# Decoder layer: sparse attention, gated delta-rule heads, and gated feed-forward network

A Trainium2 kernel in Tile, and a series of changes to it. Each change is traced through the code, then its result is given.

Weights stream from HBM as [128, 16, 128] units through three `wraw` slots; ScalarE rounds each half unit to float32r and VectorE forms the remainder, so every product with a weight unit is three TensorE matmuls over high and low parts. The first six units are interleaved by rows of x and run by `gemms_by_rows` into six PSUM accumulators, and later units run through `gemm` or `gemms`. Most other work is Python generators in `Background`: `tick(EV)` and `tick(PE)` stand around the matmuls of each half, all posts whose phase matches run, and so do matching generators among the first five non-post entries. Under `manual_schedule` the code's order is the issue order, Tile derives the semaphores, and the 272-column tiles that `R` makes share the 58 slots of `rows`.

## The inputs

The reference program's inputs, by name, type and shape:

~~~text
x: float32 [1, 256, 2048]
meta_tokens: float32 [16, 2048]
mix_pre_g: float32 [1, 2048]
w_in: float32 [1, 2048, 21200]
gdn_conv_w: float32 [1, 4, 8192]
gdn_a_log: float32 [1, 32]
gdn_dt_bias: float32 [1, 32]
gdn_norm_g: float32 [1, 128]
w_branch_gdn: float32 [1, 4096, 2048]
w_branch_att: float32 [1, 2048, 2048]
w_out: float32 [1, 2048, 2048]
mix_post_g: float32 [1, 2048]
ffn_pre_g: float32 [1, 2048]
w_up: float32 [1, 2048, 12288]
ffn_conv_w: float32 [1, 3, 12288]
ffn_conv_b: float32 [1, 12288]
w_down: float32 [1, 6144, 2048]
ffn_post_g: float32 [1, 2048]
~~~

## The kernel

This version passes the check below. Parts that the changes do not touch are left out, as marked.

~~~python
import math
from contextlib import ExitStack
import numpy as np
import concourse.bass as bass
from concourse import mybir
F = mybir.dt.float32
FR = mybir.dt.float32r
AF = mybir.ActivationFunctionType
OP = mybir.AluOpType
AX = mybir.AxisListType
P = 128
L = 272
Q0 = 14
NQ = L - Q0
D = 2048
KT = D // P
DH = 128
NEG = -1e30
TAKEN = -3.0e38
FIRST = 3.0e38
TOPK = min(256, L // 4)
LNEXP = "natural_log_exp_and_others"
_C = dict(gq=0, gk=2048, gv=4096, gz=8192, gb=12288, ga=12320, aq=12352, ak=14400, av=14656,
          iq=14912, ik=16960, iw=17088, gate_gdn=17104, gate_att=19152)
def _w_in_units():
    a = [("misc", 0), ("ik", 0), ("ak", 0), ("ak", 1), ("av", 0), ("av", 1)]
    a += [("iq", h) for h in range(16)] + [("aq", h) for h in range(16)]
    kq = lambda lo: [(n, h) for h in range(lo, lo + 8) for n in ("gk", "gq")]
    vz = lambda lo: [(n, h + e) for h in range(lo, lo + 16, 2) for n in ("gv", "gz") for e in (0, 1)]
    gates = [(n, c) for n in ("gate_att", "gate_gdn") for c in range(16)]
    return a + kq(0) + gates[:10] + vz(0) + kq(8) + gates[10:22] + vz(16) + gates[22:]
W_IN = _w_in_units()
def _ffn_units():
    a = []
    for t in range(3):
        for i in range(16):
            a += [("ug", 16 * t + i), ("uv", 16 * t + i)]
            if t and i == 1:
                a += [("down", (t - 1, c)) for c in range(16)]
    return a + [("down", (2, c)) for c in range(16)]
UNITS = W_IN + [("batt", c) for c in range(16)] + [("bgdn", (c, h)) for c in range(16) for h in range(2)]
UNITS += [("wout", c) for c in range(16)] + _ffn_units()
GROUPS = {UNITS.index(("batt", 0)): 2, UNITS.index(("wout", 0)): 2, UNITS.index(("ug", 0)): 2}
ROWS_N = 6
_K, _nk = {}, 0
for _n, _w in (("ident", 128), ("suf", 128), ("bd", 128), ("bd16", 8), ("rc", L), ("rs", L), ("sp", 16), ("lnd", 1)):
    _K[_n] = slice(_nk, _nk + _w)
    _nk += _w
_M, _nm = {}, 0
for _n, _w in (("mix_pre", 16), ("mix_post", 16), ("ffn_pre", 16), ("ffn_post", 16), ("gconv", 256),
# ... lines 51 to 71 left out
class Stream:
    RAW, HI, LO = 3, 5, 4
    def __init__(self, tc, ctx, w):
        self.nc, self.w = tc.nc, w
        self.order, u = [], 0
        while u < len(UNITS):
            us = range(u, u + GROUPS.get(u, 1))
            self.order += [(v, h) for h in range(2) for v in us]
            u += len(us)
        self.n = len(self.order)
        self.raw = ctx.enter_context(tc.tile_pool(name="wraw", bufs=self.RAW))
        self.hi_p = ctx.enter_context(tc.tile_pool(name="whi", bufs=self.HI))
        self.lo_p = ctx.enter_context(tc.tile_pool(name="wlo", bufs=self.LO))
        self.t, self.h, self.p = {}, {}, {}
        self.loaded = self.rounded = self.made = 0
    def load(self, upto):
        while self.loaded < min(upto, len(UNITS)):
            u = self.loaded
            self.t[u] = self.raw.tile([P, KT, P], F, name="wraw", tag="wraw")
            self.nc.sync.dma_start(out=self.t[u], in_=self.w[u])
            self.loaded += 1
    def load_rows(self, u, a, b):
        if not a:
            self.t[u] = self.raw.tile([P, KT, P], F, name="wraw", tag="wraw")
            self.loaded += 1
        self.nc.sync.dma_start(out=self.t[u][:, a:b, :], in_=self.w[u, :, a:b, :])
    def split_rows(self, s, a, b):
        if not a:
            self.p[s] = [p.tile([P, 8, P], FR, name=n, tag=n) for p, n in ((self.hi_p, "whi"), (self.lo_p, "wlo"))]
            self.rounded += 1
            self.made += 1
        hi, lo = (t[:, a:b, :] for t in self.p[s])
        src = self.part(s)[:, a:b, :]
        self.nc.scalar.activation(hi, src, AF.Copy)
        self.nc.vector.tensor_tensor(out=lo, in0=src, in1=hi.bitcast(F), op=OP.subtract)
    def part(self, s):
        u, h = self.order[s]
        return self.t[u][:, 8 * h:8 * h + 8, :]
    def round(self, upto):
        while self.rounded < min(upto, self.n):
            s = self.rounded
            self.h[s] = self.hi_p.tile([P, 8, P], FR, name="whi", tag="whi")
            self.nc.scalar.activation(self.h[s], self.part(s), AF.Copy)
            self.rounded += 1
    def rest(self, upto):
        while self.made < min(upto, self.n):
            s = self.made
            hi = self.h.pop(s)
            lo = self.lo_p.tile([P, 8, P], FR, name="wlo", tag="wlo")
            self.nc.vector.tensor_tensor(out=lo, in0=self.part(s), in1=hi.bitcast(F), op=OP.subtract)
            self.p[s] = (hi, lo)
            u, h = self.order[s]
            self.made += 1
            if h:
                del self.t[u]
                self.load(self.loaded + 1)
    def at(self, s):
        self.round(s + self.HI)
        self.rest(s + self.LO)
EV, PE = 0, 1
class Background:
    def __init__(self, most):
        self.q, self.most = [], most
    def add(self, g, phase=EV, post=False):
        self.q.append([g, phase, post])
    def tick(self, phase):
        n = 0
        for e in list(self.q):
            n += not e[2]
            if e[1] == phase and (e[2] or n <= self.most):
                try:
                    e[1] = next(e[0])
                except StopIteration:
                    self.q.remove(e)
    def flush(self):
        while any(e[2] for e in self.q):
            for e in [e for e in self.q if e[2]]:
                try:
                    e[1] = next(e[0])
                except StopIteration:
                    self.q.remove(e)
    def drain(self):
        while self.q:
            self.tick(EV)
            self.tick(PE)
def build(tc, x, w, cst, prm, out):
    nc = tc.nc
    with ExitStack() as ctx:
        ctx.enter_context(tc.manual_schedule())
        pool = lambda c, n, b, **k: c.enter_context(tc.tile_pool(name=n, bufs=b, **k))
# ... lines 162 to 165 left out
        S = Stream(tc, ctx, w)
        rows = pool(ctx, "rows", 58)
        def R(name, dt=F):
            return rows.tile([P, L], dt, name=name, tag="r")
        def BP(name="bp"):
            return psb.tile([P, 512], F, name=name, tag="bp")
        def MM(o, l, r, start=True, stop=True):
            nc.tensor.matmul(o, lhsT=l, rhs=r, start=start, stop=stop)
        def TT(o, a, b, op, eng=None):
            (eng or nc.vector).tensor_tensor(out=o, in0=a, in1=b, op=op)
        def STT(o, a, s, b, op0, op1):
            nc.vector.scalar_tensor_tensor(out=o, in0=a, scalar=s, in1=b, op0=op0, op1=op1)
        def TS(o, a, s1, s2, op0, op1=None, eng=None):
            e = eng or nc.vector
            if op1 is None:
                e.tensor_scalar(out=o, in0=a, scalar1=s1, scalar2=None, op0=op0)
            else:
                e.tensor_scalar(out=o, in0=a, scalar1=s1, scalar2=s2, op0=op0, op1=op1)
        def ACT(o, a, f=AF.Copy, **k):
            nc.scalar.activation(o, a, f, **k)
        def split_row(hi, lo, src, g=None):
            if g is None:
                ACT(hi, src)
                TT(lo, src, hi.bitcast(F), OP.subtract)
            else:
                ACT(hi, src, scale=g)
                STT(lo, src, g, hi.bitcast(F), OP.mult, OP.subtract)
        kc = const.tile([P, _nk], F, name="kc")
        pm = const.tile([P, _nm], F, name="pm")
        K = lambda n: kc[:, _K[n]]
        M = lambda n: pm[:, _M[n]]
        ident = K("ident")
        g0 = const.tile([P, KT], F, name="g0")
        ones = const.tile([P, P], F, name="ones")
        nc.vector.memset(ones, 1.0)
        eps = const.tile([P, 1], F, name="eps")
        nc.vector.memset(eps, 1e-6)
        ones_r = const.tile([P, P], FR, name="oner")
        nc.scalar.preload_act_table_set(LNEXP)
        ACT(ones_r, ones)
        start = ExitStack()
        sp_ = pool(start, "start", 1)
        xa = sp_.tile([P, KT, L], F, name="xa")
        nc.scalar.dma_start(out=g0, in_=prm[:, _M["mix_pre"]])
        def load_x(a, b):
            nc.sync.dma_start(out=xa[:, a:b, :], in_=x[:, a:b, :])
        load_x(0, 1)
        S.load_rows(0, 0, 4)
        S.load_rows(0, 4, 8)
        load_x(1, 2)
        S.load_rows(0, 8, 16)
        load_x(2, 4)
        S.load_rows(1, 0, 8)
        load_x(4, 6)
        S.load_rows(1, 8, 16)
        load_x(6, 8)
        S.load_rows(2, 0, 8)
        load_x(8, 10)
        S.load_rows(2, 8, 16)
        load_x(10, 12)
        load_x(12, 16)
        nc.sync.dma_start(out=kc, in_=cst)
        nc.sync.dma_start(out=pm, in_=prm)
        def total(acc, c, sq, eng, first=None):
            if c == 0 if first is None else first:
                eng.tensor_copy(out=acc, in_=sq)
            else:
                TT(acc, acc, sq, OP.add, eng)
        def split(s, n):
            hi, lo = R("sqh", FR), R("sql", FR)
            ACT(hi[:, :n], s[:, :n])
            TT(lo[:, :n], s[:, :n], hi[:, :n].bitcast(F), OP.subtract)
            return hi[:, :n], lo[:, :n]
        def sums(p, parts):
            for i, a in enumerate(parts):
                MM(p, ones_r, a, start=i == 0, stop=i == 1)
        def rstd(o, parts, n, N):
            p = BP()
            for i, ss in enumerate(parts):
                MM(p[:, :N], ones, ss[:, :N], start=i == 0, stop=i == len(parts) - 1)
            ACT(o, p[:, :N], AF.Ln, scale=1.0 / n, bias=eps)
            ACT(o, o, AF.Exp, scale=-0.5)
        bg = Background(5)
        done = set()
        free = {}
        def until(*what):
            while not done.issuperset(what):
                yield EV
        def take(**n):
            while any(free.get(k, 0) >= v for k, v in n.items()):
                yield EV
            for k in n:
                free[k] = free.get(k, 0) + 1
        def give(*ks):
            for k in ks:
                free[k] -= 1
        step = [0]
        def gemm(post, hi, lo, t0, n, acc=None, first=True, last=True, m=P, mid=None):
            p = acc if acc is not None else psg.tile([P, 512], F, name="acc", tag="acc")
            for h in range(2):
                s = step[0]
                bg.tick(EV)
                S.at(s)
                wh, wl = S.p.pop(s)
                for k in range(8):
                    a, b = hi[8 * h + k][:, t0:t0 + n], lo[8 * h + k][:, t0:t0 + n]
                    MM(p[:m, :n], wh[:, k, :m], a, start=first and h + k == 0, stop=False)
                    MM(p[:m, :n], wh[:, k, :m], b, start=False, stop=False)
                    MM(p[:m, :n], wl[:, k, :m], a, start=False, stop=last and h == 1 and k == 7)
                step[0] += 1
                bg.tick(PE)
                del a, b
                if mid and not h:
                    mid()
            if post is not None:
                bg.add(post(p), EV, True)
            return p
        def gemms(posts, hi, lo, t0, n, ms=(P, P)):
            ps = [psg.tile([P, 512], F, name="acc", tag="acc") for _ in ms]
            every = range(len(ms))
            for h, turn in [(0, every)] + ([(1, every)] if len(ms) == 2 else [(1, [g]) for g in every]):
                bg.tick(EV)
                S.at(step[0])
                ws = [(*S.p.pop(step[0] + j), ps[g], ms[g]) for j, g in enumerate(turn)]
                for k in range(8):
                    a, b = hi[8 * h + k][:, t0:t0 + n], lo[8 * h + k][:, t0:t0 + n]
                    for wh, wl, p, m in ws:
                        MM(p[:m, :n], wh[:, k, :m], a, start=h + k == 0, stop=False)
                        MM(p[:m, :n], wl[:, k, :m], a, start=False, stop=False)
                    for wh, wl, p, m in ws:
                        MM(p[:m, :n], wh[:, k, :m], b, start=False, stop=h == 1 and k == 7)
                step[0] += len(turn)
                del ws, wh, wl
                S.at(step[0] - 1)
                bg.tick(PE)
            for f, p in zip(posts or (), ps):
                bg.add(f(p), EV, True)
            return ps
        def gemms_by_rows(ps, hi, lo, n, before, after, ahead=None):
            g = len(ps)
            for j in range(2 * g):
                bg.tick(EV)
                before((8 * j + 23) // g)
                if ahead is None:
                    S.at(step[0])
                else:
                    S.round(step[0] + ahead + 1)
                    S.rest(step[0] + ahead + 1)
                wh, wl = S.p.pop(step[0])
                for k in range(8 * j // g, (8 * j + 7) // g + 1):
                    run = [i for i in range(8) if (8 * j + i) // g == k]
                    for i in run:
                        p = ps[(8 * j + i) % g][:, :n]
                        MM(p, wh[:, i], hi[k][:, :n], start=k == 0, stop=False)
                        MM(p, wl[:, i], hi[k][:, :n], start=False, stop=False)
                    for i in run:
                        MM(ps[(8 * j + i) % g][:, :n], wh[:, i], lo[k][:, :n], start=False, stop=k == KT - 1)
                step[0] += 1
                del wh, wl
                bg.tick(PE)
                after(8 * j // g)
        xh, xl = [], []
        r0 = R("r0")
        squared_x = [0]
        def x_made(upto):
            while len(xh) <= min(upto, KT - 1):
                k, h, l = len(xh), R("xh", FR), R("xl", FR)
                split_row(h, l, xa[:, k, :], g0[:, k:k + 1])
                xh.append(h)
                xl.append(l)
        def x_summed(upto):
            while squared_x[0] <= min(upto, KT - 1):
                k, sq = squared_x[0], R("sq")
                ACT(sq, xa[:, k, :], AF.Square)
                total(r0, k, sq, nc.vector)
                squared_x[0] += 1
        x_made(0)
        S.split_rows(0, 0, 4)
        S.split_rows(0, 4, 8)
        x_made(1)
        S.round(2)
        S.rest(2)
        first = [psg.tile([P, 512], F, name="acc", tag="acc") for _ in range(3)] + [BP() for _ in range(3)]
        gemms_by_rows(first, xh, xl, L, x_made, x_summed, ahead=2)
        x_summed(KT)
        start.close()
        spill = dict(
            ao=dram.tile([16, P, NQ], F, name="s_ao"), ga=dram.tile([16, P, NQ], F, name="s_ga"),
            gg=dram.tile([16, P, NQ], F, name="s_gg"), o=dram.tile([32, P, NQ], F, name="s_o"),
        )
        g_dram = dram.tile([32, L], F, name="g_dram")
        b_dram = dram.tile([32, L], F, name="b_dram")
        gp_dram = dram.tile([2, 16, 256], F, name="gp_dram")
        bp_dram = dram.tile([2, 16, 256], F, name="bp_dram")
# ... lines 360 to 366 left out
        tok = const.tile([P, 2, 32], F, name="btok")
        ntok = const.tile([P, 2, 32], F, name="nbtok")
        ng = const.tile([P, 3, 32], F, name="ng")
        iwt = const.tile([P, 2, 16], F, name="iwt")
        gtok = aw.tile([P, 32], F, name="gtok")
        def post_misc(p):
            s32, s64 = slice(0, 32), slice(32, 64)
            a, e = R("sa"), R("se")
            ea = aw.tile([P, 1], F, name="ea")
            onesr = R("onesr")
            nc.gpsimd.memset(onesr[s64, :144], 1.0)
            t = R("sm")
            TT(t[0:80], p[0:80, :L], r0[0:80], OP.mult)
            p = t
            ACT(mrow[s32], p[s32, :L], AF.Exp, scale=-1.0)
# ... lines 382 to 390 left out
            for a0, a1 in ((0, 128), (128, L)):
                nc.vector.tensor_tensor_scan(out=grow[s64, a0:a1], data0=onesr[s64, :a1 - a0],
                                             data1=mrow[s64, a0:a1], initial=0.0, op0=OP.mult, op1=OP.add)
            nc.sync.dma_start(out=g_dram, in_=grow[s64])
            for d in range(2):
                nc.sync.dma_start(out=gp_dram[d], in_=grow[32 + d:64:2, 0:256])
            TS(mrow[s32], mrow[s32], 1.0, None, OP.add)
            nc.vector.reciprocal(out=mrow[s32], in_=mrow[s32])
            nc.sync.dma_start(out=b_dram, in_=mrow[s32])
            for d in range(2):
                nc.sync.dma_start(out=bp_dram[d], in_=mrow[d:32:2, 0:256])
            bg.add(gen_misc())
        def gen_misc():
            yield EV
            yield PE
            p = BP()
            for i, a0 in enumerate((0, 128)):
                nc.tensor.transpose(p[:, 80 * i:80 * i + 80], mrow[0:80, a0:a0 + 128], ident[0:80, 0:80])
            q = p[:, 240:]
            for i, a0 in enumerate((16, 144)):
                nc.tensor.transpose(q[:, 80 * i:80 * i + 80], mrow[0:80, a0:a0 + 128], ident[0:80, 0:80])
            for i, a0 in enumerate((0, 128)):
                nc.tensor.transpose(q[:, 160 + 32 * i:192 + 32 * i], grow[32:64, a0:a0 + 128], ident[32:64, 32:64])
            yield EV
            pv = p[:, :160].rearrange("p (t c) -> p t c", t=2)
            ACT(tok, pv[:, :, 0:32])
            ACT(ntok, pv[:, :, 0:32], scale=-1.0)
            ACT(gtok, p[:, 32:64])
            ACT(iwt, q[:, :160].rearrange("p (t c) -> p t c", t=2)[:, :, 64:80])
            ACT(ng[:, 0, :], q[:, 160:192], scale=-1.0)
            ACT(ng[:, 2, :], q[:, 192:224], scale=-1.0)
            yield PE
            r = BP()
            MM(r[:, :32], K("suf"), gtok)
            yield EV
            ACT(ng[:, 1, :], r[:, :32])
            done.add("misc")
        swap = list(range(16, 32)) + list(range(16))
        def rope(dst, p, t0, n):
            sl = slice(0, 32)
            t1 = aw.tile([32, L], F, name="ro1", tag="ro1", bufs=3)
            t2 = aw.tile([32, L], F, name="ro2", tag="ro2", bufs=3)
            TT(dst[:, :n], p[:, :n], r0[:, t0:t0 + n], OP.mult)
            nc.vector.stream_shuffle(out=t2[:, :n], in_=dst[sl, :n], mask=swap)
            TT(t1[:, :n], dst[sl, :n], K("rc")[sl, t0:t0 + n], OP.mult, nc.gpsimd)
            yield EV
            TT(t2[:, :n], t2[:, :n], K("rs")[sl, t0:t0 + n], OP.mult, nc.gpsimd)
            TT(dst[sl, :n], t1[:, :n], t2[:, :n], OP.add, nc.gpsimd)
        vt = aw.tile([P, 2, 2, P], F, name="vt")
        vm = aw.tile([P, 2, P], F, name="vm")
        nc.gpsimd.memset(vm, 0.0)
        qsp = aw.tile([P, 16, 2], F, name="qsp")
        kr, aqr = {}, {}
        score = aw.tile([P, 424], F, name="score")
        SA, SB = slice(0, 144), slice(148, 420)
        nc.vector.memset(score[:, 144:148], FIRST)
        nc.vector.memset(score[:, 420:424], FIRST)
        madd = aw.tile([P, 416], F, name="madd")
        def post_k(name):
            def f(p):
                kr[name] = R("kr" + name)
                yield from rope(kr[name], p, 0, L)
                done.add(name)
            return f
        def post_av(g):
            def f(p):
                r = R("avr")
                TT(r, p[:, :L], r0, OP.mult)
                def gen():
                    t = BP()
                    for i, a0 in enumerate((16, 144, 0)):
                        nc.tensor.transpose(t[:, 128 * i:128 * i + 128], r[:, a0:a0 + 128], ident)
                    yield EV
                    ACT(vt[:, g], t[:, :256].rearrange("p (t c) -> p t c", t=2))
                    ACT(vm[:16, g], t[:16, 256:384])
                    done.add(("av", g))
                bg.add(gen(), PE)
                return
                yield
            return f
        def post_iq(h):
            def f(p):
                r = R("iqr")
                yield from rope(r, p, 16, 256)
                def gen():
                    yield from until("misc", "ik")
                    yield PE
                    q = BP()
                    MM(q[:, 0:144], r[:, 0:128], kr["ik"][:, 0:144])
                    MM(q[:, 144:416], r[:, 128:256], kr["ik"][:, 0:272])
                    yield EV
                    t = aw.tile([P, 416], F, name="relu", tag="s_a", bufs=3)
                    ACT(t, q[:, :416], AF.Relu)
                    yield EV
                    for i, (sl, a0, a1) in enumerate(((SA, 0, 144), (SB, 144, 416))):
                        c = iwt[:, i, h:h + 1]
                        if h == 0:
                            TS(score[:, sl], t[:, a0:a1], c, None, OP.mult)
                        else:
                            STT(score[:, sl], t[:, a0:a1], c, score[:, sl], OP.mult, OP.add)
                    if h == 15:
                        bg.add(gen_topk())
                bg.add(gen())
            return f
        def gen_topk():
# ... lines 496 to 499 left out
            m8 = aw.tile([P, 2, 8], F, name="m8")
# ... lines 501 to 512 left out
        psp = aw.tile([16, 2, 16], F, name="psp")
        ptsp = aw.tile([P, 2, 16], F, name="ptsp")
        nc.gpsimd.memset(ptsp, 0.0)
        def post_aq(h):
            def f(p):
                r = aqr[h] = R("aqr")
                yield from rope(r, p, Q0, NQ)
                nc.gpsimd.tensor_copy(out=qsp[:, h, :], in_=r[:, 0:2])
                if h == 15:
                    bg.add(gen_first())
                    for hh in range(16):
                        bg.add(gen_att(hh))
            return f
        SC = DH ** -0.5
        def gen_first():
# ... lines 528 to 532 left out
            s = aw.tile([16, 2, 16], F, name="s_f")
            m = aw.tile([16, 4], F, name="m_f")
# ... lines 535 to 552 left out
        def gen_att(h):
# ... lines 554 to 563 left out
            s = aw.tile([P, 416], F, name="s_a", tag="s_a", bufs=3)
            mx = aw.tile([P, 4], F, name="mx", tag="mx", bufs=3)
# ... lines 566 to 582 left out
            pt = aw.tile([P, 384], F, name="pt", tag="pt", bufs=3)
# ... lines 584 to 590 left out
            pt3 = aw.tile([P, NQ], F, name="pt3", tag="pt3", bufs=3)
# ... lines 592 to 603 left out
        ckk = inv.tile([P, 8, 2, 32], F, name="ckk")
        kq3 = inv.tile([P, 8, 2, 16], F, name="kq3")
        ktl = inv.tile([P, 2, 8, 16], F, name="ktl")
        kk_dram = dram.tile([8, 2, 4, 32, 32], F, name="kk_dram")
        k3_dram = dram.tile([8, 16, 16], F, name="k3_dram")
        t_dram = [dram.tile([16, 2, 4, 32, 32], F, name=f"t_dram{b}") for b in range(2)]
        u_dram = [dram.tile([16, 2, 4, 32, 32], F, name=f"u_dram{b}") for b in range(2)]
        q3_dram = dram.tile([8, 16, 16], F, name="q3_dram")
        w3_dram = [dram.tile([16, 16, 16], F, name=f"w3_dram{b}") for b in range(2)]
        wq_dram = [dram.tile([16, 16, 16], F, name=f"wq_dram{b}") for b in range(2)]
# ... lines 614 to 627 left out
        def post_gk(h):
            def f(p):
                raw["k", h] = R("kraw")
                yield from conv4(raw["k", h], p, 16 + h, L, 0)
            return f
        def post_gq(h):
            def f(p):
                raw["q", h] = R("qraw")
                yield from conv4(raw["q", h], p, h, NQ, 4)
                if h % 2:
                    yield EV
                    for hh in (h - 1, h):
                        ACT(raw["k", hh], raw["k", hh], AF.Silu)
                        ACT(raw["q", hh][:, :NQ], raw["q", hh][:, :NQ], AF.Silu)
                    nc.scalar.preload_act_table_set(LNEXP)
                    for hh in (h - 1, h):
                        bg.add(gen_kq(hh))
                    if h % 8 == 7:
                        bg.add(gen_inv(h // 8))
            return f
        def gen_kq(h):
# ... lines 649 to 669 left out
            kq[h] = kqp.tile([P, 2, 416], F, name="kq", tag="kq")
# ... lines 671 to 694 left out
        def gen_inv(b):
            hs = slice(16 * b, 16 * b + 16)
            lm = inv.tile([P, 32, 32], F, name="lm", tag="lm")
            pr = inv.tile([P, 32, 32], F, name="pr", tag="pr")
            tm = inv.tile([P, 32, 32], F, name="tm", tag="tm")
            gb = inv.tile([P, 32], F, name="gb", tag="gb")
            nb = inv.tile([P, 32], F, name="nb", tag="nb")
            l3, p3, x3, q3 = (R(n)[:16, :256].rearrange("p (a b) -> p a b", a=16) for n in ("l3", "p3", "x3", "q3"))
            g3 = inv.tile([16, 2, 17], F, name="g3", tag="g3")
# ... lines 704 to 708 left out
            w3[b] = const.tile([P, 16, 16], F, name=f"w3_{b}")
# ... lines 710 to 731 left out
            ei = inv.tile([16, 16], F, name="ei", tag="ei")
# ... lines 733 to 797 left out
            qs[b] = const.tile([P, 2, 8, 2, 16], F, name=f"qs_{b}")
# ... lines 799 to 805 left out
        def open_heads():
            gw.append(pool(heads, "gw", 1))
        def W(name, shape, bufs):
            return gw[0].tile(shape, F, name=name, tag=name, bufs=bufs)
        def post_gv(h):
            def f(p):
                raw["v", h] = R("vraw")
                yield from conv4(raw["v", h], p, 32 + h, L, 0)
            return f
        def post_gz(h):
            def f(p):
                raw["z", h] = R("zraw")
                TT(raw["z", h][:, :NQ], p[:, :NQ], r0[:, Q0:], OP.mult)
                if h % 2:
                    yield EV
                    for hh in (h - 1, h):
                        ACT(raw["v", hh], raw["v", hh], AF.Silu)
                        ACT(raw["z", hh][:, :NQ], raw["z", hh][:, :NQ], AF.Silu)
                    nc.scalar.preload_act_table_set(LNEXP)
                    bg.add(gen_pair(h - 1))
            return f
        def gen_pair(h):
            b, e2 = h // 16, h % 16 // 2
            hs = slice(h, h + 2)
            yield from until(("inv", b))
            yield from take(early=1)
            v, z, c = [raw.pop(("v", h + e)) for e in range(2)], [raw.pop(("z", h + e)) for e in range(2)], kq[h // 2]
            by = lambda t, i: t[:, i, hs][:, :, None]
            g = [R("grow_h") for _ in range(2)]
            for e in range(2):
                gsrc = g_dram[h + e:h + e + 1, :]
                nc.sync.dma_start(out=g[e], in_=bass.AP(tensor=gsrc.tensor, offset=gsrc.offset, ap=[[0, P], [1, L]]))
            cu = W("cu", [P, 2, 2, 2, 32], 1)
            for i, s in enumerate((u_dram[b], t_dram[b])):
                for e in range(2):
                    nc.sync.dma_start(out=cu[:, i, e], in_=s[8 * e + e2].rearrange("t b j i -> (b j) t i"))
            for _ in range(4 if e2 < 1 else 1):
                yield EV
            yield from take(late=2)
            dc = W("dc", [P, 2, 416], 1)
            for e in range(2):
                for i, (a0, n, c0) in enumerate(((0, 128, 0), (128, 144, 128), (128, 144, 272))):
                    TS(dc[:, e, c0:c0 + n], g[e][:, a0:a0 + n], ng[:, i, h + e:h + e + 1], 0.0, OP.add, OP.min, nc.gpsimd)
            del g
            yield EV
            ACT(dc, dc, AF.Exp)
            u = W("u", [P, 2, 2, P], 2)
            sh = [P, 4, 4, 32]
            TT(u.rearrange("p e t (n c) -> p (e t) n c", n=4),
               cu[:, 0].rearrange("p e t c -> p (e t) c")[:, :, None, :].to_broadcast(sh),
               K("bd").rearrange("p (n c) -> p n c", n=4)[:, None, :, :].to_broadcast(sh), OP.mult, nc.gpsimd)
            yield PE
            t, t3 = BP(), BP()
            for e in range(2):
                for i in range(2):
                    nc.tensor.transpose(t[:, 256 * e + 128 * i:256 * e + 128 * i + 128], v[e][:, 128 * i:128 * i + 128], ident)
                nc.tensor.transpose(t3[:, 128 * e:128 * e + 128], v[e][:, 144:272], ident)
            del v
            yield EV
            for c0 in (0, 272):
# ... lines 866 to 872 left out
            yield EV
            yield EV
            nn, na = W("nn", [P, 2, 416], 2), W("na", [P, 2, 402], 2)
            TT(nn, c[:, 0:1, :].to_broadcast([P, 2, 416]), dc, OP.mult)
            TT(na, c[:, 1:2, 14:].to_broadcast([P, 2, 402]), dc[:, :, 14:], OP.mult, nc.gpsimd)
            sec = lambda e, i: nn[:, e, 272 * i:272 * i + 128]
            blocks = [(slice(a, a + 32), slice(a + 32, a + 64)) for a in (0, 64)]
            four = lambda p, r: p[r, :128].rearrange("p (e t c) -> p e t c", e=2, t=2)
            yield PE
            p = BP()
            for e in range(2):
                for i in range(2):
                    for sa, sb in blocks:
# ... lines 886 to 892 left out
            for i in range(2):
                nc.gpsimd.memset(nn[64:128, :, 272 * i + 64:272 * i + 128], 0.0)
            yield PE
            p = BP()
            for e in range(2):
                for i in range(2):
                    for sa, sb in blocks:
                        MM(p[sa, 64 * e + 32 * i:64 * e + 32 * i + 32], z32[sb, e, i, :], cu[sb, 0, e, i, :])
            for e in range(2):
                for i in range(2):
                    x = 242 + 144 * i
                    STT(na[:, e, x:x + 16], qs[b][:, i, e2, e, :], dc[:, e, 255 + 144 * i:256 + 144 * i], na[:, e, x:x + 16],
                        OP.mult, OP.add)
            yield EV
            for sa, sb in blocks:
                nc.vector.tensor_copy(out=u[sa, :, :, sb], in_=four(p, sa))
            del cu, z32, dc
            two = lambda p, r=slice(0, P): p[r, :256].rearrange("p (e c) -> p e c", e=2)
            for i in range(2):
                yield PE
# ... lines 913 to 958 left out
            for p, a in zip(ps, parts):
                sums(p[:, :NQ], a)
            del parts, a
            yield EV
            for p, s in zip(ps, ss):
                ACT(s[:, :NQ], p[:, :NQ], AF.Ln, scale=1.0 / DH, bias=eps)
                ACT(s[:, :NQ], s[:, :NQ], AF.Exp, scale=-0.5)
            yield EV
            for e, (o, s) in enumerate(zip(os_, ss)):
                TT(o[:, :NQ], o[:, :NQ], s[:, :NQ], OP.mult)
                STT(o[:, :NQ], o[:, :NQ], M("gn"), z[e][:, :NQ], OP.mult, OP.mult)
                nc.sync.dma_start(out=spill["o"][h + e], in_=o[:, :NQ])
                done.add(("head", h + e))
        def post_gate(name):
            def at(c):
                def f(p):
                    r = R("gate")
                    TT(r[:, :NQ], p[:, :NQ], r0[:, Q0:], OP.mult)
                    nc.sync.dma_start(out=spill[name][c], in_=r[:, :NQ])
                    return
                    yield
                return f
            return at
        pools2 = []
        def R2(name, dt=F):
            return pools2[0].tile([P, L], dt, name=name, tag="r2")
        def reload(src, r=None):
            t = (r or R)("back")
            nc.sync.dma_start(out=t[:, :NQ], in_=src)
            return t
        posts = dict(ak=lambda g: post_k(f"ak{g}"), av=post_av,
                     iq=post_iq, aq=post_aq, gk=post_gk, gq=post_gq, gv=post_gv, gz=post_gz,
                     gate_att=post_gate("ga"), gate_gdn=post_gate("gg"))
        span = dict(iq=(16, 256), aq=(Q0, NQ), gq=(Q0 - 4, NQ + 4), gz=(Q0, NQ), gate_att=(Q0, NQ), gate_gdn=(Q0, NQ))
        first += [gemm(None, xh, xl, *span["iq"], acc=BP(), mid=lambda: rstd(r0, [r0], D, L))]
        def later(g):
            yield EV
            yield from g
        for f, p in zip([post_misc, post_k("ik")] + [posts[n](c) for n, c in W_IN[2:]], first):
            bg.add(later(f(p)) if p is first[ROWS_N] else f(p), EV, True)
        del first, p
        for name, c in W_IN[ROWS_N + 1:]:
            if not gw and done.issuperset(("att", h) for h in range(16)):
                att.close()
                open_heads()
            t0, n = span.get(name, (0, L))
            if (name, c) == W_IN[-3]:
                back = [reload(spill["ao"][k]) for k in range(8)]
            if (name, c) == W_IN[-1]:
                break
            gemm(posts[name](c), xh, xl, t0, n)
        assert gw
        ah, al = [], []
        def split_att(h):
            for k in range(8 * h, 8 * h + 8):
                xh[k] = xl[k] = None
                h_, l_ = R("ah", FR), R("al", FR)
                split_row(h_[:, :NQ], l_[:, :NQ], back.pop(0)[:, :NQ])
                ah.append(h_)
                al.append(l_)
        def mid():
            split_att(0)
            back.extend(reload(spill["ao"][k]) for k in range(8, 16))
        gemm(posts[name](c), xh, xl, t0, n, mid=mid)
        split_att(1)
        bg.flush()
        oh, ol = [None] * 32, [None] * 32
        def gen_osplit():
            t = {}
            for k in range(0, 36, 2):
                for j in (k, k + 1):
                    if j % 4 == 3:
                        yield EV
                    if j < 32:
                        t[j] = reload(spill["o"][j])
                for j in (k - 4, k - 3):
                    if j >= 0:
                        h_, l_ = oh[j], ol[j] = (R2 if j < 32 else R)("oh", FR), (R2 if j < 32 else R)("ol", FR)
                        split_row(h_[:, :NQ], l_[:, :NQ], t.pop(j)[:, :NQ])
                yield EV
        gates = {}
        cols = [(n, c) for n in ("ga", "gg") for c in range(16)]
        def gate_load(i):
            for n, c in cols[i:i + 4]:
                gates[n, c] = reload(spill[n][c])
        def gate_make(i):
            for n, c in cols[i:i + 4]:
                r = gates[n, c]
                ACT(r[:, :NQ], r[:, :NQ], AF.Sigmoid)
            nc.scalar.preload_act_table_set(LNEXP)
        def gate_ahead(i):
            if i % 4 == 2:
                gate_load(i + 2)
            if i % 4 == 0:
                gate_make(i)
        mg, mh, ml = {}, [], []
        def post_batt(c):
            def f(p):
                mg[c] = R("mg")
                TT(mg[c][:, :NQ], p[:, :NQ], gates.pop(("ga", c))[:, :NQ], OP.mult)
                return
                yield
            return f
        def post_bgdn(c):
            def f(p):
                t, m = gates.pop(("gg", c)), mg.pop(c)
                TT(t[:, :NQ], p[:, :NQ], t[:, :NQ], OP.mult)
                TT(m[:, :NQ], m[:, :NQ], t[:, :NQ], OP.add)
                h_, l_ = R("mh", FR), R("ml", FR)
                mh.append(h_)
                ml.append(l_)
                yield EV
                ACT(h_[:, :NQ], m[:, :NQ])
                yield EV
                TT(l_[:, :NQ], m[:, :NQ], h_[:, :NQ].bitcast(F), OP.subtract)
# ... lines 1074 to 1099 left out
            def f(p):
                m, s = R2("m"), R2("sq")
                ACT(s[:, :NQ], p[:, :NQ], AF.Square)
                ACT(m[:, :NQ], p[:, :NQ], scale=M("mix_post")[:, c:c + 1])
                if c == 15:
                    sums_m.append(s)
                else:
                    total(ssm[:, :NQ], c, s[:, :NQ], nc.vector if c > 12 else nc.gpsimd)
                mrows.append(m)
                return
                yield
# ... lines 1111 to 1121 left out
        def mixed(k):
            m = mrows[k]
            TT(m[:, :NQ], m[:, :NQ], ssm[:, :NQ], OP.mult, nc.gpsimd if k > 2 else nc.vector)
            TT(h2[k][:, :NQ], m[:, :NQ], h2[k][:, :NQ], OP.add)
# ... lines 1126 to 1142 left out
        NS = 256
        def post_up(name, c):
            def f(p):
                j = c + (0 if name == "ug" else 48)
                t, y = R("t_up"), R("y_up")
                cw = lambda i: M("fconv")[:, 3 * j + i:3 * j + i + 1]
                TT(t[:, :NQ], p[:, :NQ], ss2[:, :NQ], OP.mult)
                TS(y[:, :NS], t[:, 2:258], cw(2), M("fb")[:, j:j + 1], OP.mult, OP.add)
                STT(y[:, :NS], t[:, 1:257], cw(1), y[:, :NS], OP.mult, OP.add)
                STT(y[:, :NS], t[:, 0:256], cw(0), y[:, :NS], OP.mult, OP.add)
                yield EV
                if name == "ug":
                    ACT(y[:, :NS], y[:, :NS], AF.Silu)
                    half[c] = y
                else:
                    g = half.pop(c)
                    TT(y[:, :NS], y[:, :NS], g[:, :NS], OP.mult)
                    yield EV
                    h_, l_ = acth[c], actl[c] = R2("acth", FR), R2("actl", FR)
                    ACT(h_[:, :NS], y[:, :NS])
                    yield EV
                    TT(l_[:, :NS], y[:, :NS], h_[:, :NS].bitcast(F), OP.subtract)
# ... lines 1165 to 1169 left out
            def f(p):
                if t == 0:
                    acc[c] = (R2 if c > 1 else R)("acc")
                    ACT(acc[c][:, :NS], p[:, :NS])
                else:
                    TT(acc[c][:, :NS], p[:, :NS], acc[c][:, :NS], OP.add)
                if t == 2:
                    s = R("sq3")
                    ACT(s[:, :NS], acc[c][:, :NS], AF.Square)
                    ACT(acc[c][:, :NS], acc[c][:, :NS], scale=M("ffn_post")[:, c:c + 1])
                    if c == 15:
                        sums_3.append(s)
                    else:
                        total(ss3[:, :NS], c, s[:, :NS], nc.vector if c > 12 else nc.gpsimd)
                return
                yield
# ... lines 1186 to 1205 left out
        def scaled(c, e):
            TT(acc[c][:, :NS], acc[c][:, :NS], ss3[:, :NS], OP.mult, e)
        def added(c, e):
            TT(acc[c][:, :NS], acc[c][:, :NS], h2[c][:, 2:258], OP.add, e)
            (nc.scalar if c % 2 else nc.sync).dma_start(out=out[c], in_=acc[c][:, :NS])
        for i in range(0, 18, 3):
            a, b = [c for c in (i, i + 1) if c < 16], [c for c in (i + 2,) if c < 16]
            for c in a + b:
                scaled(c, nc.gpsimd if c in b else nc.vector)
            for c in a + b:
                added(c, nc.gpsimd if c in b else nc.vector)
_INS = ["x", "w", "cst", "prm"]
def _pack(i):
    f = lambda n: np.ascontiguousarray(np.asarray(i[n]))
    h = np.concatenate([f("meta_tokens"), f("x")[0]], axis=0)
    x = np.ascontiguousarray(h.T.reshape(KT, P, L).transpose(1, 0, 2))
    w_in = f("w_in")[0]
    mats = dict(batt=f("w_branch_att")[0], bgdn=f("w_branch_gdn")[0], wout=f("w_out")[0], up=f("w_up")[0],
                down=f("w_down")[0])
    w = np.zeros((len(UNITS), P, KT, P), np.float32)
    def put(u, m):
        w[u, :, :, :m.shape[1]] = m.reshape(KT, P, m.shape[1]).transpose(1, 0, 2)
    for u, (n, c) in enumerate(UNITS):
        if n == "misc":
            put(u, np.concatenate([w_in[:, _C["gb"]:_C["gb"] + 64], w_in[:, _C["iw"]:_C["iw"] + 16]], axis=1))
# ... lines 1231 to 1234 left out
        elif n == "down":
            put(u, mats[n][D * c[0]:D * c[0] + D, P * c[1]:P * c[1] + P])
        elif n in ("ug", "uv"):
            o = P * c + (0 if n == "ug" else 3 * D)
            put(u, mats["up"][:, o:o + P])
        else:
            put(u, mats[n][:, P * c:P * c + P])
    g = ROWS_N
    rows = w[:g].transpose(1, 2, 0, 3)
    w[:g] = rows.reshape(P, g, KT, P).transpose(1, 0, 2, 3)
    prm = np.zeros((P, _nm), np.float32)
    cols = lambda a: a.reshape(-1, P).T
    for n, s in (("mix_pre", "mix_pre_g"), ("mix_post", "mix_post_g"), ("ffn_pre", "ffn_pre_g"),
                 ("ffn_post", "ffn_post_g"), ("fb", "ffn_conv_b"), ("gn", "gdn_norm_g")):
        prm[:, _M[n]] = cols(f(s)[0])
    for n, s in (("gconv", "gdn_conv_w"), ("fconv", "ffn_conv_w")):
        a = f(s)[0]
        prm[:, _M[n]] = a.T.reshape(-1, P, a.shape[0]).transpose(1, 0, 2).reshape(P, -1)
    prm[32:64, _M["dt"]] = f("gdn_dt_bias")[0][:, None]
    prm[32:64, _M["alog"]] = f("gdn_a_log")[0][:, None]
    return dict(x=x, w=w, cst=_constants(), prm=prm)
def kernel(**inputs):
    import concourse.bacc as _bacc
    import concourse.tile as _tile
    from concourse.bass_utils import run_bass_kernel_spmd as _run
    arrays = _pack(inputs)
    nc = _bacc.Bacc("TRN2", target_bir_lowering=False, num_devices=1)
    args = [nc.dram_tensor(f"in_{n}_dram", arrays[n].shape, F, kind="ExternalInput").ap() for n in _INS]
    out = nc.dram_tensor("out_0_dram", (KT, P, 256), F, kind="ExternalOutput").ap()
# ... lines 1264 to 1266 left out
    got = r.results[0]["out_0_dram"]
    return np.ascontiguousarray(got.reshape(D, 256).T)[None]
~~~

## The check

Each version is built for the chip and then run in the instruction-level simulator with its race detector on. The run must end, and the outputs must be finite and agree with the reference within bounds. A version can fail by a data race (a PSUM bank conflict among them), a semaphore race, a deadlock, NaN or inf, wrong values, a read of memory that it has not written, or a refusal by the build. The simulator fills memory that was never written with NaN and refuses most reads of bytes that still belong to an earlier tile. Tile gives a tile its slot at its first write; tiles of one tag take their slots in the order in which the code first writes them, while other ready work may be reordered; a deadlock over slots is found when the kernel is built.

## Change 1, to the kernel above

~~~diff
--- before.py
+++ after.py
@@ -399,10 +399,8 @@
             nc.sync.dma_start(out=b_dram, in_=mrow[s32])
             for d in range(2):
                 nc.sync.dma_start(out=bp_dram[d], in_=mrow[d:32:2, 0:256])
-            bg.add(gen_misc())
+            bg.add(gen_misc(), PE)
         def gen_misc():
-            yield EV
-            yield PE
             p = BP()
             for i, a0 in enumerate((0, 128)):
                 nc.tensor.transpose(p[:, 80 * i:80 * i + 80], mrow[0:80, a0:a0 + 128], ident[0:80, 0:80])
~~~

The change queues `gen_misc` in the PE phase and drops its two leading yields, so its transposes are issued at the first PE tick after `post_misc`. Two things are to be checked: whether the `bp` tile that `gen_misc` takes there gets a slot whose earlier readers are already issued, and whether `mrow` and `grow` are completely written ahead of the transposes that read them.

Three `acc` tiles and five `bp` tiles are unread together in the opening: three `BP()` accumulators, the `acc=BP()` of the first `iq` unit and the tile in `rstd`. Each fills one 2 KiB bank, and the Trainium skill's PSUM page gives eight, so `bp` has five slots. When `gen_misc` takes `p`, `rstd`'s `Ln` has been issued, and the `ak1`, `av0` and `av1` accumulators were read in the first EV tick. The `iq` generators stop at `until("misc", "ik")`, so the other queued users are the two `post_av` generators. Unread are at most their two `t` tiles and the first `iq` accumulator, three of five, and a slot with issued readers exists.

`bg.add(gen_misc(), PE)` is the last statement of `post_misc`. `tick` walks `list(self.q)`, a copy, so the generator's body starts at a later PE tick, after both scans into `grow` and the `reciprocal` into `mrow` are traced. Tile makes the transposes wait for those writes, which need nothing from later TensorE work. The dropped yields held no instruction.

Verdict: it passes the check.

Result: the version passed the check.

## Change 2, on top of change 1

~~~diff
--- before.py
+++ after.py
@@ -209,21 +209,16 @@
         nc.scalar.dma_start(out=g0, in_=prm[:, _M["mix_pre"]])
         def load_x(a, b):
             nc.sync.dma_start(out=xa[:, a:b, :], in_=x[:, a:b, :])
-        load_x(0, 1)
-        S.load_rows(0, 0, 4)
-        S.load_rows(0, 4, 8)
-        load_x(1, 2)
-        S.load_rows(0, 8, 16)
-        load_x(2, 4)
-        S.load_rows(1, 0, 8)
-        load_x(4, 6)
-        S.load_rows(1, 8, 16)
-        load_x(6, 8)
-        S.load_rows(2, 0, 8)
-        load_x(8, 10)
-        S.load_rows(2, 8, 16)
-        load_x(10, 12)
+        load_x(0, 2)
+        for q in range(2):
+            for u in range(3):
+                S.load_rows(u, 4 * q, 4 * q + 4)
+            load_x(2 + 2 * q, 4 + 4 * q)
+        load_x(8, 12)
         load_x(12, 16)
+        for u in range(3):
+            S.load_rows(u, 8, 16)
+        S.load(S.RAW)
         nc.sync.dma_start(out=kc, in_=cst)
         nc.sync.dma_start(out=pm, in_=prm)
         def total(acc, c, sq, eng, first=None):
@@ -245,6 +240,27 @@
                 MM(p[:, :N], ones, ss[:, :N], start=i == 0, stop=i == len(parts) - 1)
             ACT(o, p[:, :N], AF.Ln, scale=1.0 / n, bias=eps)
             ACT(o, o, AF.Exp, scale=-0.5)
+        xh, xl = [], []
+        for k in range(KT):
+            h, l = R("xh", FR), R("xl", FR)
+            split_row(h, l, xa[:, k, :], g0[:, k:k + 1])
+            if k in (1, 3):
+                for v in range(3):
+                    S.split_rows(v, 2 * k - 2, 2 * k + 2)
+            xh.append(h)
+            xl.append(l)
+        S.round(5)
+        S.rest(4)
+        r0, ssb, odd = R("r0"), R("ssb"), []
+        for k in range(KT):
+            sq = R("sq")
+            ACT(sq, xa[:, k, :], AF.Square)
+            if k % 2:
+                odd.append(sq)
+            else:
+                total(ssb, k, sq, nc.gpsimd)
+        del sq
+        start.close()
         bg = Background(5)
         done = set()
         free = {}
@@ -301,54 +317,6 @@
             for f, p in zip(posts or (), ps):
                 bg.add(f(p), EV, True)
             return ps
-        def gemms_by_rows(ps, hi, lo, n, before, after, ahead=None):
-            g = len(ps)
-            for j in range(2 * g):
-                bg.tick(EV)
-                before((8 * j + 23) // g)
-                if ahead is None:
-                    S.at(step[0])
-                else:
-                    S.round(step[0] + ahead + 1)
-                    S.rest(step[0] + ahead + 1)
-                wh, wl = S.p.pop(step[0])
-                for k in range(8 * j // g, (8 * j + 7) // g + 1):
-                    run = [i for i in range(8) if (8 * j + i) // g == k]
-                    for i in run:
-                        p = ps[(8 * j + i) % g][:, :n]
-                        MM(p, wh[:, i], hi[k][:, :n], start=k == 0, stop=False)
-                        MM(p, wl[:, i], hi[k][:, :n], start=False, stop=False)
-                    for i in run:
-                        MM(ps[(8 * j + i) % g][:, :n], wh[:, i], lo[k][:, :n], start=False, stop=k == KT - 1)
-                step[0] += 1
-                del wh, wl
-                bg.tick(PE)
-                after(8 * j // g)
-        xh, xl = [], []
-        r0 = R("r0")
-        squared_x = [0]
-        def x_made(upto):
-            while len(xh) <= min(upto, KT - 1):
-                k, h, l = len(xh), R("xh", FR), R("xl", FR)
-                split_row(h, l, xa[:, k, :], g0[:, k:k + 1])
-                xh.append(h)
-                xl.append(l)
-        def x_summed(upto):
-            while squared_x[0] <= min(upto, KT - 1):
-                k, sq = squared_x[0], R("sq")
-                ACT(sq, xa[:, k, :], AF.Square)
-                total(r0, k, sq, nc.vector)
-                squared_x[0] += 1
-        x_made(0)
-        S.split_rows(0, 0, 4)
-        S.split_rows(0, 4, 8)
-        x_made(1)
-        S.round(2)
-        S.rest(2)
-        first = [psg.tile([P, 512], F, name="acc", tag="acc") for _ in range(3)] + [BP() for _ in range(3)]
-        gemms_by_rows(first, xh, xl, L, x_made, x_summed, ahead=2)
-        x_summed(KT)
-        start.close()
         spill = dict(
             ao=dram.tile([16, P, NQ], F, name="s_ao"), ga=dram.tile([16, P, NQ], F, name="s_ga"),
             gg=dram.tile([16, P, NQ], F, name="s_gg"), o=dram.tile([32, P, NQ], F, name="s_o"),
@@ -837,7 +805,7 @@
             for i, s in enumerate((u_dram[b], t_dram[b])):
                 for e in range(2):
                     nc.sync.dma_start(out=cu[:, i, e], in_=s[8 * e + e2].rearrange("t b j i -> (b j) t i"))
-            for _ in range(4 if e2 < 1 else 1):
+            for _ in range(3 if e2 < 1 else 1):
                 yield EV
             yield from take(late=2)
             dc = W("dc", [P, 2, 416], 1)
@@ -988,14 +956,16 @@
                      iq=post_iq, aq=post_aq, gk=post_gk, gq=post_gq, gv=post_gv, gz=post_gz,
                      gate_att=post_gate("ga"), gate_gdn=post_gate("gg"))
         span = dict(iq=(16, 256), aq=(Q0, NQ), gq=(Q0 - 4, NQ + 4), gz=(Q0, NQ), gate_att=(Q0, NQ), gate_gdn=(Q0, NQ))
-        first += [gemm(None, xh, xl, *span["iq"], acc=BP(), mid=lambda: rstd(r0, [r0], D, L))]
-        def later(g):
-            yield EV
-            yield from g
-        for f, p in zip([post_misc, post_k("ik")] + [posts[n](c) for n, c in W_IN[2:]], first):
-            bg.add(later(f(p)) if p is first[ROWS_N] else f(p), EV, True)
+        first = gemms(None, xh, xl, 0, L, ms=(80, P, P))
+        for k in range(8):
+            total(r0, k, odd[k], nc.vector)
+        del odd
+        first += [gemm(None, xh, xl, 0, L, acc=BP())]
+        rstd(r0, [r0, ssb], D, L)
+        for f, p in zip((post_misc, post_k("ik"), post_k("ak0"), post_k("ak1")), first):
+            bg.add(f(p), EV, True)
         del first, p
-        for name, c in W_IN[ROWS_N + 1:]:
+        for name, c in W_IN[4:]:
             if not gw and done.issuperset(("att", h) for h in range(16)):
                 att.close()
                 open_heads()
@@ -1025,8 +995,6 @@
             t = {}
             for k in range(0, 36, 2):
                 for j in (k, k + 1):
-                    if j % 4 == 3:
-                        yield EV
                     if j < 32:
                         t[j] = reload(spill["o"][j])
                 for j in (k - 4, k - 3):
@@ -1237,9 +1205,6 @@
             put(u, mats["up"][:, o:o + P])
         else:
             put(u, mats[n][:, P * c:P * c + P])
-    g = ROWS_N
-    rows = w[:g].transpose(1, 2, 0, 3)
-    w[:g] = rows.reshape(P, g, KT, P).transpose(1, 0, 2, 3)
     prm = np.zeros((P, _nm), np.float32)
     cols = lambda a: a.reshape(-1, P).T
     for n, s in (("mix_pre", "mix_pre_g"), ("mix_post", "mix_post_g"), ("ffn_pre", "ffn_pre_g"),
~~~

The change replaces the row-interleaved opening with up-front splitting of x, a three-unit `gemms` and plain packing, and drops a yield each from `gen_pair` and `gen_osplit`. Two things are to be checked: whether `S.order` hands out weight halves in the order in which `gemms` pairs them with `hi` and `lo`, and whether each `wraw` tile is released before a later load needs its slot.

`GROUPS` still has keys only for `batt`, `wout` and `ug`, so `GROUPS.get(u, 1)` is 1 at unit 0 and `S.order` begins (0,0), (0,1), (1,0), (1,1), (2,0), (2,1). `gemms` with `ms=(80, P, P)` pops steps 0, 1 and 2 together for `h` = 0 and multiplies all three with `hi[0]` to `hi[7]`. It then pops steps 3, 4 and 5 singly for `h` = 1. Accumulator 0 (`misc`) gets (0,0) and (1,1), accumulator 1 (`ik`) gets (0,1) and (2,0), and accumulator 2 (`ak0`) gets (1,0) and (2,1). Only steps 0 and 5 meet their own accumulator and rows.

`split_rows` deletes nothing, so unit 0 stays in `S.t`. `S.rest(4)` makes step 3, (1,1), deletes unit 1 after its last read is traced, and loads unit 3. From there unit 0 and two others are in `S.t`, and every later load follows a delete. Nothing stalls.

All shapes fit and all values are finite, but the gates, the index keys and the attention keys of `ak0` are built from mixed weights, so the output is wrong.

Verdict: it gives wrong values.

Result: the version gave wrong values.

~~~text
output 0 (1, 256, 2048): relative error 3.551e-01 (under 2e-2 is asked for); farthest at (0, 182, 1461): 0.4740079641342163 for -3.4227254390716553
~~~

## Change 3, to the kernel above

~~~diff
--- before.py
+++ after.py
@@ -876,6 +876,7 @@
             TT(nn, c[:, 0:1, :].to_broadcast([P, 2, 416]), dc, OP.mult)
             TT(na, c[:, 1:2, 14:].to_broadcast([P, 2, 402]), dc[:, :, 14:], OP.mult, nc.gpsimd)
             sec = lambda e, i: nn[:, e, 272 * i:272 * i + 128]
+            yield EV
             blocks = [(slice(a, a + 32), slice(a + 32, a + 64)) for a in (0, 64)]
             four = lambda p, r: p[r, :128].rearrange("p (e t c) -> p e t c", e=2, t=2)
             yield PE
@@ -991,11 +992,8 @@
                      gate_att=post_gate("ga"), gate_gdn=post_gate("gg"))
         span = dict(iq=(16, 256), aq=(Q0, NQ), gq=(Q0 - 4, NQ + 4), gz=(Q0, NQ), gate_att=(Q0, NQ), gate_gdn=(Q0, NQ))
         first += [gemm(None, xh, xl, *span["iq"], acc=BP(), mid=lambda: rstd(r0, [r0], D, L))]
-        def later(g):
-            yield EV
-            yield from g
         for f, p in zip([post_misc, post_k("ik")] + [posts[n](c) for n, c in W_IN[2:]], first):
-            bg.add(later(f(p)) if p is first[ROWS_N] else f(p), EV, True)
+            bg.add(f(p), EV, True)
         del first, p
         for name, c in W_IN[ROWS_N + 1:]:
             if not gw and done.issuperset(("att", h) for h in range(16)):
~~~

The change adds an EV yield to `gen_pair` after `na` and starts the first `iq` post in the same tick as the other opening posts. Two things are to be checked: whether the single-slot `cu` and `dc` are free when the next pair writes them, and whether every `rope` begun in one tick finds `ro1` and `ro2` slots whose earlier readers are already issued.

`W_IN` puts the first `gv` and `gz` units behind all `iq` and `aq` units, and `gen_pair` is queued only by `post_gz`. The first writes of `cu` and `dc`, and the added yield, therefore come long after the opening posts, where the order already breaks.

Seven posts now start in one EV tick, and four of them enter `rope`: `ik`, `ak0`, `ak1` and the first `iq`. Up to its `yield EV` each writes one `ro2` with `stream_shuffle` on VectorE and one `ro1` on GpSimd; both tags have `bufs=3`. The multiply and add that read them are GpSimd instructions traced in the next EV tick.

The Trainium skill's PSUM page calls both queues strict FIFO. The fourth `ro1` write stands on GpSimd ahead of the three adds that would free its slot, so neither moves. The fourth `stream_shuffle` waits for `ro2`, freed by the same adds. Behind it on VectorE stand the subtractions of `S.rest`, the last readers of `wraw`, so the next weight load finds all three slots held. The circle is closed.

Verdict: it deadlocks.

Result: the version deadlocked.

~~~text
DeadlockException: Deadlock detected!
Tile wraw_760 (needed by I-761, InstDMACopy from kernel.py::91) is waiting for a slot of tag 'wraw' (without tag= or offset=, a tile's tag is its name) of pool 'wraw' (bufs=3); all of that tag's slots are held by wraw_495, wraw_562, wraw_655.
Tile ro1_751 (needed by I-755, InstTensorTensor from kernel.py::175) is waiting for a slot of tag 'ro1' (without tag= or offset=, a tile's tag is its name) of pool 'attw' (bufs=3); all of that tag's slots are held by ro1_729, ro1_735, ro1_741.
Tile ro2_752 (needed by I-754, InstStreamShuffle from kernel.py::434) is waiting for a slot of tag 'ro2' (without tag= or offset=, a tile's tag is its name) of pool 'attw' (bufs=3); all of that tag's slots are held by ro2_730, ro2_736, ro2_742.
[cut]
~~~
